# A change to a kernel

A Trainium2 kernel in raw Bass. Each change is traced through the code before it is run; then its result is given, and at the end why.

## The inputs

From the reference program:

~~~python
D_MODEL = 1024
BATCH = 1
SEQ = 512
DEPTH = 2
DEC_BATCH = 1
DEC_SEQ = 512
PAST_LEN = 128
N_MIXERS = 2
N_POOL_LAYERS = (DEPTH + 1) // 2
N_ATTN_LAYERS = DEPTH // 2
POOL_WINDOWS = (2, 4, 8, 16)
N_POOL_GROUPS = len(POOL_WINDOWS)
POOL_GROUP_DIM = D_MODEL // N_POOL_GROUPS
HEAD_DIM = 128
N_HEADS = D_MODEL // HEAD_DIM
N_KV_HEADS = 2
GQA_GROUP = N_HEADS // N_KV_HEADS
QKV_DIM = (N_HEADS + 2 * N_KV_HEADS) * HEAD_DIM
ROPE_AXIS_DIM = HEAD_DIM // 2
ROPE_THETA = 10000.0
GRID_W = 64
Q_BLOCK = 128
D_FF = int(math.ceil(8 * D_MODEL / 3 / 256) * 256)
EPS = 1e-6
kernel_name = "hybrid_pool_gqa_axialrope_encoder"
_drawn_inputs = setup_inputs
def setup_inputs(seed: int = 0) -> dict:
    key = jax.random.key(seed)
    ks = jax.random.split(key, 16)
    f32 = jnp.float32
    nrm = lambda k, shape, s: jax.random.normal(k, shape, f32) * s
    return {
        "x_prompt": nrm(ks[0], (BATCH, SEQ, D_MODEL), 1.0),
        "x_sample": nrm(ks[1], (DEC_BATCH, DEC_SEQ, D_MODEL), 1.0),
        "norm_mix": 1.0 + nrm(ks[2], (DEPTH, D_MODEL), 0.05),
        "norm_ffn": 1.0 + nrm(ks[3], (DEPTH, D_MODEL), 0.05),
        "pool_w": nrm(ks[4], (N_POOL_LAYERS, N_POOL_GROUPS, POOL_GROUP_DIM, POOL_GROUP_DIM), POOL_GROUP_DIM ** -0.5),
        "pool_b": nrm(ks[5], (N_POOL_LAYERS, N_POOL_GROUPS, POOL_GROUP_DIM), 0.02),
        "pool_scale": 1.0 + nrm(ks[6], (N_POOL_LAYERS, D_MODEL), 0.1),
        "attn_w_qkv": nrm(ks[7], (N_ATTN_LAYERS, D_MODEL, QKV_DIM), D_MODEL ** -0.5),
        "attn_q_gain": 1.0 + nrm(ks[8], (N_ATTN_LAYERS, HEAD_DIM), 0.05),
        "attn_k_gain": 1.0 + nrm(ks[9], (N_ATTN_LAYERS, HEAD_DIM), 0.05),
        "attn_w_o": nrm(ks[10], (N_ATTN_LAYERS, N_HEADS * HEAD_DIM, D_MODEL), (N_HEADS * HEAD_DIM) ** -0.5),
        "ffn_w_gate_up": nrm(ks[11], (DEPTH, D_MODEL, 2 * D_FF), D_MODEL ** -0.5),
        "ffn_w_down": nrm(ks[12], (DEPTH, D_FF, D_MODEL), D_FF ** -0.5),
    }
def setup_inputs(seed=0):
    import zlib
    import numpy as np
    out = dict(_drawn_inputs(seed))
    spreads = {}
    factors = {'attn_q_gain': 8.0, 'attn_k_gain': 8.0}
    for name, (base, spread) in spreads.items():
        noise = np.random.default_rng([zlib.crc32(name.encode()), seed]).standard_normal(out[name].shape)
        drawn = base * np.exp(spread * noise) if base else spread * noise
        out[name] = __import__('jax').numpy.asarray(drawn.astype(out[name].dtype))
    for name, factor in factors.items():
        out[name] = (out[name] * factor).astype(out[name].dtype)
    return out
~~~

## The kernel

This version passes the check below. Parts that the changes do not touch are left out, as marked.

~~~python
from contextlib import ExitStack
import concourse.bass as bass
from concourse import mybir
F32 = mybir.dt.float32
F32R = mybir.dt.float32r
ALU = mybir.AluOpType
ACT = mybir.ActivationFunctionType
AX = mybir.AxisListType
P = 128
D = 1024
KC = D // P
T = 512
NB = 2
DFF = 2816
NF = DFF // P
NPAIR = NF // 2
HEADS, KVH, HD = 8, 2, 128
EPS = 1e-6
WINDOWS = (2, 4, 8, 16)
NT = T // P
REACH = max(WINDOWS) // 2
BAND = P + 2 * REACH
UNIT = 1024
# ... lines 24 to 30 left out
BESIDE = {a: ("p", N_PLAIN + a) for a in range(1, 8)} | {a: ("w", a - 8) for a in range(8, 16)}
BESIDE[0] = ("v", 1)
RING_WO = 4
V_MIX, V_FFN, V_PB, V_PS, V_QG, V_KG = 0, 16, 32, 40, 48, 49
N_VEC = 50
V_BS = 50
# ... lines 37 to 41 left out
def build(nc, x_prompt, x_sample, norm_mix, norm_ffn, pool_w, pool_b, pool_scale, w_qkv, q_gain,
          k_gain, w_o, w_gu, w_down, rope_cos, rope_sin, band_tab, y_prompt, y_sample):
    with ExitStack() as ctx:
        base = (nc.sbuf_base + 31) // 32 * 32
        K = 1024
        def at(name, shape, dt, off):
            return nc.alloc_sbuf_tensor_at(name, shape, dt, offset=base + off)
        o_x, o_h, o_act, o_ring, o_raw, o_tmp, o_const = 0, 32 * K, 96 * K, 128 * K, 176 * K, 188 * K, 204 * K
        x = at("x", [P, KC, NB * T], F32, o_x)
        half_hi = [at(f"half_hi{i}", [P, KC, T], F32R, o_h + 32 * K * i) for i in range(2)]
        half_lo = [at(f"half_lo{i}", [P, KC, T], F32R, o_h + 32 * K * i + 16 * K) for i in range(2)]
        k_hi = at("k_hi", [P, KVH, NB * T], F32R, o_act)
        k_lo = at("k_lo", [P, KVH, NB * T], F32R, o_act + 8 * K)
        v_hi = at("v_hi", [P, KVH, NB * T // P, HD], F32R, o_act + 16 * K)
        v_lo = at("v_lo", [P, KVH, NB * T // P, HD], F32R, o_act + 24 * K)
        band = at("band", [P, len(WINDOWS), 3, BAND], F32, o_act + 16 * K)
        pw_hi = at("pw_hi", [P, 2, UNIT], F32R, o_act + 24 * K)
# ... lines 59 to 70 stand in the diff
        sq_ring = {1: [tmp[4], tmp[5], tmp[2], tmp[1]], 2: late[3:7], 3: [tmp[2]]}
        qg, rot, qsq, cos_t, sin_t = tmp[0:2], tmp[2:4], tmp[4:6], tmp[6], tmp[7]
        vec_in = at("vec_in", [N_VEC, P], F32, o_tmp)
        H = [{"B11": o_h, "B21": o_h + 16 * K, "T2": o_h + 32 * K, "B22": o_h + 48 * K},
             {"B11": o_h + 32 * K, "B21": o_h + 48 * K, "T2": o_h, "B22": o_h + 16 * K}]
        for layer in range(2):
            H[layer] |= {"T4": o_act, "T3": o_act + 16 * K, "T1": o_ring + 32 * K}
            H[layer] = {k: at(f"h{layer}_{k}", [P, 4, 2, T], F32R, off) for k, off in H[layer].items()}
        f_t4 = at("f_t4", [P, 4, 2, T], F32, o_act)
        f_t3 = at("f_t3", [P, 4, 2, T], F32, o_act + 16 * K)
        f_t2 = [at(f"f_t2_{layer}", [P, 4, 2, T], F32, o_h + (32 * K, 0)[layer]) for layer in range(2)]
        ring = at("ring", [P, 7, 2, T], F32R, o_ring)
        s_tmp = at("s_tmp", [P, 2, T], F32, o_ring + 28 * K)
        wd = {k: at(f"wd_{k}", [P, NPAIR, T], F32, o_h + 22 * K * i) for i, k in enumerate(("A11", "A12", "A21", "A22"))}
# ... lines 85 to 90 left out
        q_store = [at(f"q_store{b}", [P, HEADS, T], F32, o_ring + 16 * K * (1 + b)) for b in range(NB)]
        prob = at("prob", [P, 4, T], F32, o_h)
        pt_hi = at("pt_hi", [P, 4, T], F32R, o_h + 8192)
        qs_hi = at("qs_hi", [P, 2, T], F32R, o_h + 16384)
        qs_lo = at("qs_lo", [P, 2, T], F32R, o_h + 20480)
        qs_of = [(qs_hi[:, a % 2, :], qs_lo[:, a % 2, :]) for a in range(2 * HEADS)]
        qs_of[0] = tuple(v[:, 0, NT:2 * NT, :].rearrange("p t d -> p (t d)") for v in (v_hi, v_lo))
        pt_lo = at("pt_lo", [P, 4, T], F32R, o_h + 24576)
        o_hi0 = [at(f"o_hi0_{h}", [P, T], F32R, o_act + i * K) for h, i in enumerate((0, 8, 16, 24, 4, 12, 20, 28))]
        o_lo0 = at("o_lo0", [P, HEADS, T], F32R, o_ring + 16 * K)
        o_hi1, o_lo1 = at("o_hi1", [P, HEADS, T], F32R, o_h), at("o_lo1", [P, HEADS, T], F32R, o_h + 16384)
        o_hi = [[o_hi0[h][:, :] for h in range(HEADS)], [o_hi1[:, h, :] for h in range(HEADS)]]
        o_lo = [[o_lo0[:, h, :] for h in range(HEADS)], [o_lo1[:, h, :] for h in range(HEADS)]]
# ... lines 104 to 109 stand in the diff
        rinv = at("rinv", [P, 8], F32, o_const + 1600)
        epst = at("epst", [P, 2], F32, o_const + 1632)
        q_inv = at("q_inv", [P, NB * HEADS * T // P], F32, o_const + 1664)
        n_inv = at("n_inv", [P, NB * NT], F32, o_const + 1952)
        k_inv = at("k_inv", [P, NB * KVH * NT], F32, o_const + 1984)
        assert base + o_const + 2048 <= nc.sbuf_usable_end, (base + o_const, nc.sbuf_usable_end)
        bank = [ctx.enter_context(nc.psum_tensor(f"bank{i}", [P, T], F32)) for i in range(8)]
        b_gate, b_up, b_down = bank[0:2], bank[2:4], bank[4:8]
# ... lines 118 to 120 left out
        def sem(name):
            return ctx.enter_context(nc.semaphore(name))
        x_in = [sem(f"x_in{i}") for i in range(NB * NT)]
        vec_landed, band_in = sem("vec_landed"), [sem("band_in0"), sem("band_in1")]
# ... lines 125 to 132 stand in the diff
        n_sq, n_acc, n_add, n_ms, n_sqrt = sem("n_sq"), sem("n_acc"), sem("n_add"), sem("n_ms"), sem("n_sqrt")
        n_rstd, n_wide, n_stat = sem("n_rstd"), sem("n_wide"), sem("n_stat")
        n_full, n_hi, n_lo = sem("n_full"), sem("n_hi"), sem("n_lo")
        m_band, m_hi, m_lo, m_filled, m_x = sem("m_band"), sem("m_hi"), sem("m_lo"), sem("m_filled"), sem("m_x")
        fr_in = [sem(f"fr_in{i}") for i in range(RAW)]
        f_sum, f_hi, f_lo = sem("f_sum"), sem("f_hi"), sem("f_lo")
        h_full, h_t, h_tp, h_hi, h_lo = sem("h_full"), sem("h_t"), sem("h_tp"), sem("h_hi"), sem("h_lo")
        d_p = {k: sem(f"d_p{k}") for k in range(1, 8)}
        s_p1, s_p5, s_u2, s_g0, s_g1 = sem("s_p1"), sem("s_p5"), sem("s_u2"), sem("s_g0"), sem("s_g1")
        c11, c12, c22, act0, act1 = sem("c11"), sem("c12"), sem("c22"), sem("act0"), sem("act1")
        t_1, t_2, t_3, t_4 = sem("t_1"), sem("t_2"), sem("t_3"), sem("t_4")
        stored = {k: sem(f"stored_{k}") for k in D_ACT}
        wd_in = {k: [sem(f"wd_in_{k}_{i}") for i in range(NBLK // 2)] for k in wd}
        ab_in = [sem(f"ab_in{i}") for i in range(RAW)]
        s2_sum, w2_hi, w2_lo, a2_hi, a2_lo = sem("s2_sum"), sem("w2_hi"), sem("w2_lo"), sem("a2_hi"), sem("a2_lo")
        block_done, rows_done, rows_added = sem("block_done"), sem("rows_done"), sem("rows_added")
        proj_done, p_sq, p_gain, p_ms, p_sqrt = sem("proj_done"), sem("p_sq"), sem("p_gain"), sem("p_ms"), sem("p_sqrt")
        rot_in = [sem("rot_in0"), sem("rot_in1")]
        p_r, p_cos, p_sin, p_sum, p_fin, p_hi, p_done = (sem("p_r"), sem("p_cos"), sem("p_sin"), sem("p_sum"),
                                                        sem("p_fin"), sem("p_hi"), sem("p_done"))
        v_half = sem("v_half")
        v_filled, v_hi_done, v_lo_done, tables_in = sem("v_filled"), sem("v_hi_done"), sem("v_lo_done"), sem("tables_in")
        a_qhi, a_q, s_filled, a_max, a_exp = sem("a_qhi"), sem("a_q"), sem("s_filled"), sem("a_max"), sem("a_exp")
        a_rinv, a_prob, pt_filled, a_pthi, a_ptlo = sem("a_rinv"), sem("a_prob"), sem("pt_filled"), sem("a_pthi"), sem("a_ptlo")
        o_filled, o_copied = sem("o_filled"), sem("o_copied")
        p_wide, p_red = sem("p_wide"), sem("p_red")
        o0_hi, o0_split, o1_hi, o1_split = sem("o0_hi"), sem("o0_split"), sem("o1_hi"), sem("o1_split")
# ... lines 160 to 166 stand in the diff
            return i % 2 if i < A_WO + KC else (i - A_WO) % RING_WO
        def raw_of(i):
            return (i + RAW - 1) % RAW
        def q_of(h, b):
# ... lines 171 to 210 left out
        def unit_landed(eng, layer, i, gate):
            n = unit(layer, i, gate)
            eng.wait_ge(fr_in[n % RAW], 16 * (n // RAW + 1))
# ... lines 214 to 225 left out
        def block_over(eng, layer, k):
            q, jj = k // NBLK, k % NBLK
            if jj == NBLK - 1:
                eng.wait_ge(rows_done, 28 * layer + 4 * (q + 1))
            else:
                eng.wait_ge(block_done, 35 * layer + 5 * q + jj + 1)
        def s2_of(jj):
            n = min(2, NPAIR - 2 * jj)
            return s2_a[:, 2 * jj:2 * jj + n, :] if jj < 2 else s2_b[:, 2 * jj - 4:2 * jj - 4 + n, :]
        def y_copied(eng, u):
            eng.wait_ge(y_dve if u % 2 else y_act, u // 2 + 1)
# ... lines 237 to 243 stand in the diff
                prev = n - RAW - 2 * NF * layer
                c = prev // 2
                q.wait_ge(f_sum, 4 * (NF * layer + c + 1))
                if prev % 2:
# ... lines 248 to 251 left out
            q.dma_start(raw[:, n % RAW, :].rearrange("p (k f) -> p k f", k=KC),
# ... lines 253 to 256 left out
        def _(sp):
# ... lines 258 to 281 left out
            def store(layer, j, name, tile):
                sp.dma_start(act_d[layer, D_ACT.index(name), :, j, :], tile[:, :]).then_inc(stored[name], 16)
# ... lines 284 to 301 left out
            def load_wd(layer, name, jj):
                last = NF * (layer + 1)
# ... lines 304 to 312 left out
                two, half = int(name[2]) - 1, int(name[1]) - 1
# ... lines 314 to 373 left out
                    for name, jj in later[2 * (k - 3):2 * (k - 2)]:
                        load_wd(layer, name, jj)
            def load_x(b):
                for i in range(NT):
# ... lines 378 to 388 stand in the diff
                sp.wait_ge(p_gain, p + 1)
                for dst, src in ((0, 1), (1, 0), (2, 3), (3, 2)):
                    sp.dma_start(rot[p % 2][32 * dst:32 * dst + 32, :],
                                 qg[p % 2][32 * src:32 * src + 32, :]).then_inc(rot_in[p % 2], 16)
# ... lines 393 to 421 left out
            for h in range(2):
                y_copied(sp, 12 + 2 * h)
                y_copied(sp, 13 + 2 * h)
                cols = slice(T + 2 * P * h, T + 2 * P * (h + 1))
                sp.dma_start(last_cols[:, :, cols], yout[:, NT:2 * NT, cols]).then_inc(y_out, 16)
            sp.wait_ge(y_out, 16 * (2 * NT + 2))
        def wait_unit_used(eng, i):
            b, j = i // N_QKV, i % N_QKV
            if i >= NB * N_QKV:
                eng.wait_ge(wo_filled, i - NB * N_QKV + 1)
            elif j == VAL_UNIT[b]:
                eng.wait_ge(v_half, b + 1)
            elif j == VAL_UNIT[b] + 1:
                eng.wait_ge(v_filled, 2 * (b + 1))
            else:
                eng.wait_ge(proj_done, N_PROJ * b + (j if j < VAL_UNIT[b] else j - 2) + 1)
# ... lines 438 to 453 left out
        def _(pe):
            def product(out, parts, first, last, done=None):
                n = len(parts)
                for i, (w, m) in enumerate(parts):
                    ins = pe.matmul(out, w, m, start=first and i == 0, stop=last and i == n - 1)
                if done is not None:
                    ins.then_inc(done, 1)
            def three(whi, wlo, mhi, mlo):
                return [(whi, mhi), (whi, mlo), (wlo, mhi)]
            def w_chunk(i, k):
                return aw[:, slot(i), 0, k * P:(k + 1) * P], aw[:, slot(i), 1, k * P:(k + 1) * P]
            def columns(src, out, first):
                for i in range(NT):
                    ins = pe.matmul(out[:, i:i + 1], src[:, i * P:(i + 1) * P], ones[:, 0:1],
                                    start=first and i == 0, stop=True, skip_group_check=True)
                return ins
            def spread(cols, first, out):
                for i in range(NT):
                    ins = pe.transpose(out[:, i * P:(i + 1) * P],
                                       cols[:, first + i:first + i + 1].to_broadcast([P, P]), ident[:, :])
                return ins
            def sum_square(k, r, out):
# ... lines 476 to 479 left out
                ins = columns(sq_tile(k, r), out, k == 1 and c == 0)
                ins.then_inc(n_add, 1)
            def mean_square(k, b, out):
                pe.wait_ge(n_acc, acc_count(k, last_of(k, b)))
                return columns(stat[b], out, True)
            def wide(k, b, out):
# ... lines 486 to 491 stand in the diff
                    ins = pe.transpose(bank[c][:, i * P:(i + 1) * P], xin[0][:, i, c * P:(c + 1) * P], ident[:, :])
                    if i == NT - 1:
                        ins.then_inc(x_turned, 1)
# ... lines 495 to 500 stand in the diff
                        pe.wait_ge(x_in[NT + i], 16)
                for c in chunks:
                    if c < 4:
                        pe.wait_ge(m_x, 4 + c + 1)
# ... lines 505 to 586 stand in the diff
            pool(1, 3)
            turn_x([6])
            pool(1, 4)
            pool(1, 5)
            turn_x([7])
            mean_square(1, 0, bank[3]).then_inc(n_ms, 1)
            mix(1, 0, (0,))
            pool(1, 6)
            wide(1, 0, bank[3])
            mix(1, 0, (1,))
            mix(1, 1, (0,))
            mix(1, 1, (1,))
# ... lines 599 to 608 left out
            def gate_up(layer, i, k):
# ... lines 610 to 631 left out
                for j in range(4):
                    if i == 0:
                        pe.wait_ge(h_lo, 28 * layer + 4 * ("B11", "B21", "T1", "T2", "B22", "T3", "T4").index(moving) + j + 1)
                    whi, wlo = ring[:, p, 0, j * P:(j + 1) * P], ring[:, p, 1, j * P:(j + 1) * P]
                    for t, (w, m) in enumerate(three(whi, wlo, h[:, j, 0, :], h[:, j, 1, :])):
                        ins = pe.matmul(out[:, :], w, m, start=k in (1, 2, 5) and j == 0 and t == 0,
                                        stop=k in (2, 3, 4) and j == 3 and t == 2, skip_group_check=True)
                ins.then_inc(d_p[k], 1)
            def down_block(layer, k):
# ... lines 641 to 645 left out
                for f in range(n):
                    first = jj == 0 and f == 0
                    for m in range(4):
# ... lines 649 to 658 left out
                        for t, (w, h) in enumerate(three(whi, wlo, a2[:, s, f, 0, :], a2[:, s, f, 1, :])):
                            ins = pe.matmul(banks[m][:, :], w, h, start=q in (0, 1, 3) and first and t == 0,
# ... lines 661 to 665 left out
            def turn_y(u):
# ... lines 667 to 672 left out
                for c in range(4):
# ... lines 674 to 679 left out
                    ins = pe.transpose(bank[u % 4][:, c * P:(c + 1) * P], src, ident[:, :])
# ... lines 681 to 757 left out
            def head_square(p, out, bank_free):
# ... lines 759 to 763 left out
                for i in range(NT):
                    ins = pe.matmul(out[:, i:i + 1], qsq[p % 2][:, i * P:(i + 1) * P], ones[:, 0:1],
                                    start=True, stop=True)
                ins.then_inc(p_ms, 1)
            def head_turn(p, out):
# ... lines 769 to 775 left out
                for i in range(NT):
                    ins = pe.transpose(out[:, i * P:(i + 1) * P], qsq[p % 2][:, i * P:(i + 1) * P], ident[:, :])
# ... lines 778 to 781 left out
            def values(b, banks, quarter, tiles=None):
                half = quarter // 2
# ... lines 784 to 788 left out
                for t in range(2 * (quarter % 2), 2 * (quarter % 2) + 2) if tiles is None else tiles:
                    parts = []
# ... lines 791 to 797 left out
                    for i, (w, m) in enumerate(parts):
                        ins = pe.matmul(out, w, m, start=half == 0 and t % 2 == 0 and i == 0,
# ... lines 800 to 942 left out
        def _(act):
# ... lines 944 to 966 left out
            def root(k, b, src):
# ... lines 968 to 971 left out
                nc.scalar.activation(n_inv[:, NT * b:NT * (b + 1)], src[:, 0:NT], ACT.Sqrt, bias=epst[:, 0:1],
                                     scale=1.0 / D).then_inc(n_sqrt, 1)
# ... lines 974 to 1044 left out
            def snap_p5(layer, i):
# ... lines 1046 to 1053 left out
                nc.scalar.copy(act_tiles(layer, i)[2][:, :], bank_of(i)[2][:, :]).then_inc(s_p5, 1)
            def snap_u2(layer, i):
# ... lines 1056 to 1062 left out
                nc.scalar.copy(act_tiles(layer, i)[1][:, :], bank_of(i)[0][:, :]).then_inc(s_u2, 1)
# ... lines 1064 to 1072 left out
            def down_w_hi(layer, k):
# ... lines 1074 to 1097 left out
                nc.scalar.copy(w2[:, k % 3, 0:n, 0, :], src).then_inc(w2_hi, 1)
            def down_a_hi(layer, k):
                n, kk = blk_len(k), N_BLOCK * layer + k
                act.wait_ge(ab_in[kk % RAW], 16 * (kk // RAW + 1))
                nc.scalar.copy(a2[:, (k + 1) % 3, 0:n, 0, :], raw2[:, act_slot(layer, k), 0:n, :]).then_inc(a2_hi, 1)
# ... lines 1103 to 1105 left out
            for row, src in ((V_MIX, norm_mix.rearrange("l (c p) -> (l c) p", p=P)),
                             (V_FFN, norm_ffn.rearrange("l (c p) -> (l c) p", p=P)),
                             (V_PB, pool_b.rearrange("l g (c p) -> (l g c) p", p=P)),
                             (V_PS, pool_scale.rearrange("l (c p) -> (l c) p", p=P)),
                             (V_QG, q_gain), (V_KG, k_gain)):
                act.dma_start(vec_in[row:row + src.shape[0], :], src).then_inc(vec_landed, 16)
            act.wait_ge(eps_made, 2)
            nc.scalar.activation(n_inv[:, 0:1], epst[:, 0:1], ACT.Sqrt)
            def token_square(b, tiles=range(NT)):
                for i in tiles:
# ... lines 1116 to 1177 stand in the diff
            w_split(0, 0, G_A11)
            square(1, 4, x_mixed)
            square(1, 5, x_mixed)
            move_x(1, 1)
            pooled_hi(1, 0)
            pooled_hi(1, 1)
            square(1, 6, x_mixed)
            move_x(1, 2)
            pooled_hi(1, 2)
            square(1, 7, x_mixed)
            move_x(1, 3)
            pooled_hi(1, 3)
            move_x(1, 4)
# ... lines 1191 to 1331 left out
            def gain(p, src):
# ... lines 1333 to 1341 left out
                nc.scalar.activation(qg[p % 2][:, :], src[:, :], ACT.Copy,
                                     scale=vec[:, g:g + 1]).then_inc(p_gain, 1)
            def head_root(p, src):
                if p % N_PROJ < KVH:
                    act.wait_ge(p_ms, p + 1)
                    nc.scalar.activation(k_inv[:, key_cols(p)], src[:, 0:NT], ACT.Sqrt, bias=epst[:, 0:1],
                                         scale=1.0 / HD).then_inc(p_sqrt, 1)
                else:
                    act.wait_ge(p_red, p - KVH + 1)
                    nc.scalar.activation(q_inv[:, q_cols(p)], q_inv[:, q_cols(p)], ACT.Sqrt,
                                         bias=epst[:, 1:2]).then_inc(p_sqrt, 1)
            def late_root(half):
                p = N_PLAIN + 4 * half
                act.wait_ge(p_ms, p + 4)
                nc.scalar.activation(q_inv[:, slice(q_cols(p).start, q_cols(p + 3).stop)],
                                     b_side[1][:, 4 * NT * half:4 * NT * (half + 1)], ACT.Sqrt,
                                     bias=epst[:, 1:2]).then_inc(p_sqrt, 4)
# ... lines 1359 to 1397 left out
            def exps(a, tiles=range(4)):
                for i in tiles:
# ... lines 1400 to 1405 left out
                    nc.scalar.activation(prob[:, i, :], b_score[s % 2][:, :], ACT.Exp, bias=nmax[:, s % 8:s % 8 + 1], scale=-1.0,
                                         accum_out=rsum[:, s % 8:s % 8 + 1]).then_inc(a_exp, 1)
# ... lines 1408 to 1517 left out
        def _(dve):
# ... lines 1519 to 1522 left out
            def inverse(k, b):
                cols = n_inv[:, NT * b:NT * (b + 1)]
# ... lines 1525 to 1549 left out
            def b1_full(layer, c):
                g = GAIN[2 * layer + 1] + c
                if c < 4:
                    dve.wait_ge(n_wide, 4 * layer + 2)
                    scale = bank[5]
                else:
                    dve.wait_ge(n_stat, 4 * layer + 2)
                    scale = stat[1]
# ... lines 1558 to 1601 left out
            def w_split(layer, i, p, n=1):
# ... lines 1603 to 1615 left out
                if n == 2:
                    hi, lo = ring[:, p:p + 2, 0, :], ring[:, p:p + 2, 1, :]
                else:
                    hi, lo = ring[:, p, 0, :], ring[:, p, 1, :]
# ... lines 1620 to 1688 left out
            def down_w_lo(layer, k):
# ... lines 1690 to 1692 left out
                nc.vector.tensor_tensor(w2[:, k % 3, 0:n, 1, :], src, w2[:, k % 3, 0:n, 0, :].bitcast(F32),
                                        ALU.subtract).then_inc(w2_lo, 1)
            def down_a_lo(layer, k):
                s, n = (k + 1) % 3, blk_len(k)
                dve.wait_ge(a2_hi, N_BLOCK * layer + k + 1)
                nc.vector.tensor_tensor(a2[:, s, 0:n, 1, :], raw2[:, act_slot(layer, k), 0:n, :],
                                        a2[:, s, 0:n, 0, :].bitcast(F32), ALU.subtract).then_inc(a2_lo, 1)
# ... lines 1700 to 1702 left out
            def down_sum(layer, n):
# ... lines 1704 to 1708 left out
                part = blk(jj)
                if n < 12 and n % 2 == 0:
                    dve.wait_ge(w2_lo, N_BLOCK * layer + jj + 1)
                    dve.wait_ge(wd_in["A21"][jj // 2], 32 * (layer + 1))
                    nc.vector.tensor_tensor(wd["A11"][:, part, :], wd["A11"][:, part, :], wd["A21"][:, part, :],
                                            ALU.subtract).then_inc(s2_sum, 1)
# ... lines 1715 to 1722 left out
                elif n < 18:
                    nc.vector.tensor_tensor(wd["A21"][:, part, :], wd["A21"][:, part, :], wd["A22"][:, part, :],
                                            ALU.add).then_inc(s2_sum, 1)
                else:
                    dve.wait_ge(w2_lo, N_BLOCK * layer + NBLK + jj + 1)
                    dve.wait_ge(s2_sum, done + 2 * jj + 2)
                    nc.vector.tensor_tensor(wd["A12"][:, part, :], wd["A12"][:, part, :], s2_of(jj), ALU.subtract
                                            ).then_inc(s2_sum, 1)
            def add_rows(layer, q):
                for m in range(4):
                    dve.wait_ge(rows_done, 28 * layer + 4 * q + m + 1)
                    b, c = ((1, 0), (1, 0), (0, 0), (0, 4), (0, 4), (0, 0), (1, 4))[q]
                    xc = x[:, c + m, tok(b)]
                    nc.vector.tensor_tensor(xc, d_bank[0 if q in (0, 2, 4, 6) else 1][m][:, :], xc, ALU.add
                                            ).then_inc(rows_added, 1)
            def token_inverse(n, first, last):
                dve.wait_ge(t_root, n + 1)
                cols = tok_rms[:, first:last]
                nc.vector.reciprocal(cols, cols).then_inc(t_inv, 1)
# ... lines 1742 to 1820 stand in the diff
            pooled_lo(1, 4)
            inverse(1, 0)
            add_mixed(1, 0)
            pooled_lo(1, 5)
            b0_full(0, 0)
            add_mixed(1, 1)
            b0_full(0, 1)
            add_mixed(1, 2)
            pooled_lo(1, 6)
            add_mixed(1, 3)
            b0_full(0, 2)
            pooled_lo(1, 7)
# ... lines 1833 to 2001 left out
            def rope(p):
# ... lines 2003 to 2008 left out
                if j < KVH:
# ... lines 2010 to 2012 left out
                    scale = b_side[0] if p == 1 else b_up[0]
# ... lines 2014 to 2072 left out
            def add_wo(w):
                dve.wait_ge(wo_filled, w + 1)
                xc = x[:, w % KC, tok(w // KC)]
# ... lines 2076 to 2100 left out
            for a in range(16):
                kind, n = BESIDE[a]
# ... lines 2103 to 2155 left out
            for h in range(4, HEADS):
                dve.wait_ge(o1_hi, h + 1)
                nc.vector.tensor_tensor(o_lo[1][h], q_of(h, 1), o_hi[1][h].bitcast(F32),
                                        ALU.subtract).then_inc(o1_split, 1)
# ... lines 2160 to 2182 left out
            def copy_y(u):
                dve.wait_ge(y_turned, u + 1)
                if u < 8:
                    nc.vector.tensor_copy(yout[:, u // 2, T:D], bank[u % 4][:, :]).then_inc(y_dve, 1)
# ... lines 2187 to 2206 left out
        def _(pool):
            nc.gpsimd.memset(ident[:, :], 0.0).then_inc(ident_made, 1)
            pool.wait_ge(ident_made, 1)
            nc.gpsimd.affine_select(out=ident[:, :], in_=ident[:, :], compare_op=ALU.not_equal, fill=1.0,
                                    base=0, pattern=[[-1, P]], channel_multiplier=1).then_inc(ident_made, 1)
# ... lines 2212 to 2217 stand in the diff
                    return
                i = acc_count(k, r)
                pool.wait_ge(n_sq, 16 * (k - 1) + r + 1)
                if i >= 2:
                    pool.wait_ge(n_acc, i - 1)
                nc.gpsimd.tensor_tensor(out=stat[b][:, :], in0=stat[b][:, :], in1=sqr[i % 2][:, :],
                                        op=ALU.add).then_inc(n_acc, 1)
            def block_sums_13(layer, i):
# ... lines 2226 to 2229 left out
                nc.gpsimd.tensor_tensor(out=up[:, 0:T], in0=up[:, 0:T], in1=gate[:, 0:T], op=ALU.subtract
# ... lines 2231 to 2256 left out
            def times_cos(p):
                pool.wait_ge(rot_in[p % 2], 64 * (p // 2 + 1))
                nc.gpsimd.tensor_tensor(out=qg[p % 2][:, :], in0=qg[p % 2][:, :], in1=cos_t[:, :],
                                        op=ALU.mult).then_inc(p_cos, 1)
# ... lines 2261 to 2263 left out
            def split_q(a):
# ... lines 2265 to 2274 left out
                hi, lo = qs_of[a]
                nc.gpsimd.tensor_scalar(hi, src, 1.0, 0.0, ALU.mult, ALU.add).then_inc(a_qhi, 1)
                pool.wait_ge(a_qhi, a + 1)
                nc.gpsimd.tensor_tensor(out=lo, in0=src, in1=hi.bitcast(F32),
                                        op=ALU.subtract).then_inc(a_q, 1)
# ... lines 2280 to 2284 left out
            for a in range(16):
                if a + 2 < 16:
                    split_q(a + 2)
                kind, n = BESIDE[a]
# ... lines 2289 to 2305 left out
def tables():
# ... lines 2307 to 2316 left out
    band = np.zeros((P, len(WINDOWS), 3, BAND), np.float32)
    for g, w in enumerate(WINDOWS):
        for kind, i in enumerate((0, 1, NT - 1)):
            first = max(i * P - REACH, 0)
            for tt in range(first, min((i + 1) * P + REACH, T)):
                lo, hi = max(tt - w // 2, 0), min(tt + w // 2, T)
# ... lines 2323 to 2329 left out
def kernel(**inputs):
# ... lines 2331 to 2335 left out
    cos, sin, band = tables()
# ... lines 2337 to 2345 left out
~~~

## The check

Each version is built for the chip and then run in the instruction-level simulator with its race detector on. The run must end, and the outputs must be finite and agree with the reference within bounds. A version can fail by a data race, a semaphore race, a deadlock, NaN or inf, wrong values, a read of memory that it has not written, or a refusal by the build. The simulator fills memory that was never written with NaN and refuses most reads of bytes that still belong to an earlier tile.

## Change 1, to the kernel above

~~~diff
--- before.py
+++ after.py
@@ -59,12 +59,13 @@
         pw_lo = at("pw_lo", [P, 2, UNIT], F32R, o_ring + 8 * K)
         aw = at("aw", [P, RING_WO, 2, UNIT], F32R, o_ring)
         raw = at("raw", [P, RAW, UNIT], F32, o_raw)
-        xin = [at("xin0", [P, NT, D], F32, o_h + 32 * K), at("xin1", [P, NT, D], F32, o_act)]
-        xrms = [[at("xrms0_0", [P, 2, D], F32, o_h + 48 * K), at("xrms0_1", [P, 2, D], F32, o_h + 56 * K)],
-                [at("xrms1_0", [P, 2, D], F32, o_ring + 32 * K), at("xrms1_1", [P, 2, D], F32, o_ring + 40 * K)]]
+        xin = [at("xin0", [P, NT, D], F32, o_h + 32 * K), at("xin1", [P, NT, D], F32, o_h + 64 * K)]
+        xrms = at("xrms", [P, NT, D], F32, o_h + 48 * K)
+        sband = at("sband", [P, NT, len(WINDOWS), BAND], F32, o_h + 80 * K)
         yout = at("yout", [P, NB * NT, D], F32, o_h)
         tmp = [at(f"tmp{i}", [P, T], F32, o_tmp + i * T * 4) for i in range(8)]
         scrap = at("scrap", [P, D], F32, o_tmp + 4 * T * 4)
+        scrap_dve = at("scrap_dve", [P, T], F32, o_tmp + 6 * T * 4)
         full, sqr, stat = tmp[2:4], tmp[4:6], tmp[6:8]
         late = [at(f"late{i}", [P, T], F32, o_act + i * K) for i in (2, 6, 10, 14, 18, 22, 26)]
         full_of, stat_of = {0: full, 1: late[0:2]}, {0: stat[0], 1: late[2]}
@@ -104,6 +105,7 @@
         ident = at("ident", [P, P], F32, o_const)
         ones = at("ones", [P, P], F32, o_const + 512)
         vec = at("vec", [P, 64], F32, o_const + 1024)
+        rest_ms = vec[:, 60:61]
         tok_rms = at("tok_rms", [P, NB * NT], F32, o_const + 1280)
         nmax = at("nmax", [P, 8], F32, o_const + 1536)
         rsum = at("rsum", [P, 8], F32, o_const + 1568)
@@ -125,8 +127,9 @@
         ident_made, ones_made, eps_made = sem("ident_made"), sem("ones_made"), sem("eps_made")
         vec_turned, vec_ready = sem("vec_turned"), sem("vec_ready")
         t_sq, t_root, t_inv, t_norm = sem("t_sq"), sem("t_root"), sem("t_inv"), sem("t_norm")
+        t_rest, t_band = sem("t_rest"), sem("t_band")
         x_turned, x_moved, x_moved_dve = sem("x_turned"), sem("x_moved"), sem("x_moved_dve")
-        pw_in = [sem(f"pw_in{i}") for i in range(2)]
+        pw_in = [sem(f"pw_in{i}") for i in range(3)]
         pw_hi_done, pw_lo_done = sem("pw_hi_done"), sem("pw_lo_done")
         raw_in = [sem(f"raw_in{i}") for i in range(RAW)]
         w_hi, w_lo = sem("w_hi"), sem("w_lo")
@@ -160,7 +163,19 @@
         wo_filled, wo_added = sem("wo_filled"), sem("wo_added")
         y_turned, y_act, y_dve, y_out = sem("y_turned"), sem("y_act"), sem("y_dve"), sem("y_out")
         block = ctx.enter_context(nc.Block())
-        MOVED_ACT = 6
+        BY_ACT, BY_DVE = (0, 1, 2, 3, 5), (4, 6, 7)
+        MOVED_ACT = len(BY_ACT)
+        def moved(eng, c):
+            if c in BY_ACT:
+                eng.wait_ge(x_moved, BY_ACT.index(c) + 1)
+            else:
+                eng.wait_ge(x_moved_dve, BY_DVE.index(c) + 1)
+        def turned_bank(c):
+            return bank[min(c, 4)] if c < 5 else bank[3]
+        def pool_bank(q):
+            return bank[5 + q] if q < 3 else bank[q % 3]
+        def mix_bank(q):
+            return b_down[(q + 1) % 4]
         def tok(b):
             return slice(b * T, (b + 1) * T)
         def slot(i):
@@ -237,7 +252,7 @@
         def load_gu(q, layer, i, gate):
             n = unit(layer, i, gate)
             if layer == 0 and n < 2:
-                q.wait_ge(pw_lo_done, 4 * (n + 1))
+                q.wait_ge(pw_lo_done, 2 * (n + 1))
             elif layer == 1 and i < 2 and (i, gate) != (1, 1):
                 q.wait_ge(w_lo, N_ATT)
             elif n >= RAW:
@@ -378,11 +393,13 @@
                     sp.dma_start(xin[b][:, i, :], (x_prompt, x_sample)[b][0][i * P:(i + 1) * P, :]
                                  ).then_inc(x_in[NT * b + i], 16)
             load_x(0)
-            for i in range(2):
-                sp.dma_start(band[:, 2 * i:2 * i + 2, :, :], band_tab[:, 2 * i:2 * i + 2]).then_inc(band_in[i], 16)
-                sp.dma_start(raw[:, i, :].rearrange("p (g k e) -> p g k e", g=2, k=2),
-                             pool_w[0, 2 * i:2 * i + 2].rearrange("g (k p) e -> p g k e", p=P)
-                             ).then_inc(pw_in[i], 16)
+            sp.dma_start(band[:, 0:2, :, :], band_tab[:, 0:2]).then_inc(band_in[0], 16)
+            for g in range(2):
+                sp.dma_start(raw[:, 0, g * T:(g + 1) * T].rearrange("p (k e) -> p k e", k=2),
+                             pool_w[0, g].rearrange("(k p) e -> p k e", p=P)).then_inc(pw_in[g], 16)
+            sp.dma_start(band[:, 2:4, :, :], band_tab[:, 2:4]).then_inc(band_in[1], 16)
+            sp.dma_start(raw[:, 1, :].rearrange("p (g k e) -> p g k e", g=2, k=2),
+                         pool_w[0, 2:4].rearrange("g (k p) e -> p g k e", p=P)).then_inc(pw_in[2], 16)
             load_x(1)
             load_ffn(0)
             def rotate(p):
@@ -486,6 +503,8 @@
                 pe.wait_ge(n_rstd, 2 * (k - 1) + b + 1)
                 spread(n_inv, NT * b, out).then_inc(n_wide, 1)
             pe.wait_ge(ident_made, 2)
+            for _ in range(11):
+                pe.transpose(bank[KC - 1][:, 0:P], ident[:, :], ident[:, :])
             def turn_rows(i, chunks):
                 pe.wait_ge(x_in[i], 16)
                 for c in chunks:
@@ -495,6 +514,11 @@
             def turn_vec():
                 pe.wait_ge(vec_landed, 6 * 16)
                 pe.transpose(bank[KC - 1][:, 0:N_VEC], vec_in[:, :], ident[0:N_VEC, 0:N_VEC]).then_inc(vec_turned, 1)
+            def turn_late(c):
+                moved(pe, 3 if c == 5 else c - 1)
+                for i in range(NT):
+                    ins = pe.transpose(turned_bank(c)[:, i * P:(i + 1) * P], xin[0][:, i, c * P:(c + 1) * P], ident[:, :])
+                ins.then_inc(x_turned, 1)
             def turn_x(chunks):
                 if chunks[0] == 0:
                     for i in range(NT):
@@ -505,82 +529,86 @@
                     else:
                         pe.wait_ge(x_moved, MOVED_ACT + c - 3)
                     for i in range(NT):
-                        ins = pe.transpose(b_down[c % 4][:, i * P:(i + 1) * P], xin[1][:, i, c * P:(c + 1) * P],
+                        ins = pe.transpose(mix_bank(c)[:, i * P:(i + 1) * P], xin[1][:, i, c * P:(c + 1) * P],
                                            ident[:, :])
                     ins.then_inc(x_turned, 1)
             def pool_tile(b, c, i):
                 q = KC * b + c
                 first, last = max(i * P - REACH, 0), min((i + 1) * P + REACH, T)
                 kind = 0 if i == 0 else 2 if i == NT - 1 else 1
-                return pe.matmul(bank[q % 3][:, first:last], xrms[b][i // 2][:, i % 2, c * P:(c + 1) * P],
-                                 band[:, c // 2, kind, 0:last - first], start=i == 0, stop=i == NT - 1,
+                rows, taps = (xin[1], sband[:, i, c // 2, :]) if b else (xrms, band[:, c // 2, kind, :])
+                return pe.matmul(pool_bank(q)[:, first:last], rows[:, i, c * P:(c + 1) * P], taps[:, 0:last - first], start=i == 0, stop=i == NT - 1,
                                  skip_group_check=True)
             def pool(b, c):
                 q = KC * b + c
-                pe.wait_ge(m_lo, q - 2)
+                if 3 <= q < 6:
+                    moved(pe, q - 3)
+                else:
+                    pe.wait_ge(m_lo, q - 2)
                 if q == 4:
                     pe.wait_ge(band_in[1], 16)
+                    pe.wait_ge(t_norm, 2 * NT)
+                elif q == KC + 4:
+                    pe.wait_ge(t_band, 2 * NT)
                 for i in range(NT):
-                    if c == 0:
-                        pe.wait_ge(t_norm, NT * b + i + 1)
+                    if q == KC:
+                        pe.wait_ge(t_band, i + 1)
                     ins = pool_tile(b, c, i)
                 ins.then_inc(m_band, 1)
             def pool_first():
                 pe.wait_ge(band_in[0], 16)
+                pe.wait_ge(vec_ready, 1)
                 for i in range(NT):
                     pe.wait_ge(t_norm, i + 1)
                     for c in range(3):
-                        if i == 0:
-                            pe.wait_ge(x_moved, c + 1)
                         ins = pool_tile(0, c, i)
                         if i == NT - 1:
                             ins.then_inc(m_band, 1)
             def mix(b, g, ms=(0, 1)):
-                pe.wait_ge(pw_lo_done, 2 * g + 2)
-                pe.wait_ge(m_lo, KC * b + 2 * g + 2)
+                pe.wait_ge(pw_lo_done, g + 1)
                 for m in ms:
                     q, t = KC * b + 2 * g + m, 4 + 2 * g + m
                     if g >= 2:
                         pe.wait_ge(m_x, q - 3)
-                    elif b == 0 and t >= MOVED_ACT:
-                        pe.wait_ge(x_moved_dve, t - MOVED_ACT + 1)
-                    else:
-                        pe.wait_ge(x_moved, MOVED_ACT * b + t + 1)
-                    parts = []
+                    elif b == 1:
+                        pe.wait_ge(x_moved, MOVED_ACT + t + 1)
+                    elif q == 3:
+                        moved(pe, 4)
                     for k in range(2):
+                        pe.wait_ge(m_lo, KC * b + 2 * g + k + 1)
                         lo = (g % 2) * 512 + k * 256 + m * P
                         s = g // 2
-                        parts += three(pw_hi[:, s, lo:lo + P], pw_lo[:, s, lo:lo + P],
-                                       half_hi[b][:, 2 * g + k, :], half_lo[b][:, 2 * g + k, :])
-                    product(b_down[q % 4][:, :], parts, True, True, m_filled)
+                        product(mix_bank(q)[:, :], three(pw_hi[:, s, lo:lo + P], pw_lo[:, s, lo:lo + P],
+                                                         half_hi[b][:, 2 * g + k, :], half_lo[b][:, 2 * g + k, :]),
+                                k == 0, k == 1, m_filled if k == 1 else None)
             for i in range(2):
-                turn_rows(i, range(KC - 1))
+                turn_rows(i, range(5))
             turn_vec()
-            turn_rows(2, range(KC - 1))
-            pe.wait_ge(vec_ready, 1)
-            for i in range(3):
-                turn_rows(i, (KC - 1,))
-            turn_rows(3, range(KC))
+            for i in range(2, NT):
+                turn_rows(i, range(5))
             pool_first()
             pool(0, 3)
             mix(0, 0, (0,))
             mix(0, 0, (1,))
             pool(0, 4)
+            mix(0, 1, (0,))
             pool(0, 5)
-            mix(0, 1, (0,))
             mix(0, 1, (1,))
+            turn_late(5)
             pool(0, 6)
             mix(0, 2, (0,))
             pool(0, 7)
+            turn_late(6)
             mix(0, 2, (1,))
             mix(0, 3, (0,))
+            turn_late(7)
             turn_x([0])
             mix(0, 3, (1,))
             turn_x([1])
+            turn_x([2])
             pool(1, 0)
             pool(1, 1)
             pool(1, 2)
-            turn_x([2])
             turn_x([3])
             turn_x([4])
             turn_x([5])
@@ -1116,62 +1144,62 @@
                     act.wait_ge(x_in[NT * b + i], 16)
                     if NT * b + i > 0:
                         act.wait_ge(t_sq, NT * b + i)
-                    nc.scalar.activation(scrap[:, :], xin[b][:, i, :], ACT.Square,
+                    n = T if NT * b + i == NT - 1 else D
+                    nc.scalar.activation(scrap[:, 0:n], xin[b][:, i, 0:n], ACT.Square,
                                          accum_out=tok_rms[:, NT * b + i:NT * b + i + 1]).then_inc(t_sq, 1)
             def token_root(first, last):
                 act.wait_ge(t_sq, last)
                 cols = tok_rms[:, first:last]
-                nc.scalar.activation(cols, cols, ACT.Sqrt, bias=epst[:, 0:1], scale=1.0 / D).then_inc(t_root, 1)
+                if last == NT:
+                    act.wait_ge(t_rest, 2)
+                nc.scalar.activation(cols, cols, ACT.Sqrt, bias=rest_ms if last == NT else epst[:, 0:1],
+                                     scale=1.0 / D).then_inc(t_root, 1)
             def move_x(b, c):
                 act.wait_ge(x_turned, KC * b + c + 1)
-                src = b_down[c % 4] if b else bank[c]
+                src = mix_bank(c) if b else turned_bank(c)
                 nc.scalar.activation(x[:, c, tok(b)], src[:, :], ACT.Identity,
                                      bias=vec[:, V_BS + c:V_BS + c + 1]).then_inc(x_moved, 1)
             def pooled_hi(b, c):
                 q = KC * b + c
                 act.wait_ge(m_band, q + 1)
-                nc.scalar.copy(half_hi[b][:, c, :], bank[q % 3][:, :]).then_inc(m_hi, 1)
+                nc.scalar.activation(half_hi[b][:, c, :], pool_bank(q)[:, :], ACT.Copy,
+                                     scale=vec[:, V_MIX + c:V_MIX + c + 1]).then_inc(m_hi, 1)
             def x_mixed(c, b):
                 act.wait_ge(m_x, KC * b + c + 1)
-            def gained_hi(u, j):
-                act.wait_ge(pw_in[u], 16)
-                part = slice(256 * j, 256 * (j + 1))
-                nc.scalar.activation(pw_hi[:, u, part], raw[:, u, part], ACT.Copy,
-                                     scale=vec[:, V_MIX + 4 * u + j:V_MIX + 4 * u + j + 1]).then_inc(pw_hi_done, 1)
+            def pw_split_hi(g):
+                act.wait_ge(pw_in[min(g, 2)], 16)
+                part = slice((g % 2) * T, (g % 2 + 1) * T)
+                nc.scalar.copy(pw_hi[:, g // 2, part], raw[:, g // 2, part]).then_inc(pw_hi_done, 1)
             token_square(0, (0, 1))
             token_root(0, 2)
-            token_square(0, (2, 3))
-            token_root(2, NT)
+            token_square(0, (2,))
+            token_root(2, 3)
+            token_square(0, (3,))
+            token_root(3, NT)
             act.wait_ge(vec_ready, 2)
             move_x(0, 0)
-            move_x(0, 1)
-            move_x(0, 2)
-            move_x(0, 3)
-            gained_hi(0, 0)
-            move_x(0, 4)
-            move_x(0, 5)
+            pw_split_hi(0)
             pooled_hi(0, 0)
             pooled_hi(0, 1)
-            gained_hi(0, 1)
-            gained_hi(0, 2)
+            pw_split_hi(1)
             pooled_hi(0, 2)
-            gained_hi(0, 3)
+            move_x(0, 1)
+            pooled_hi(0, 3)
+            move_x(0, 2)
+            pooled_hi(0, 4)
+            pw_split_hi(2)
+            pooled_hi(0, 5)
+            move_x(0, 3)
             token_square(1, (0,))
-            pooled_hi(0, 3)
-            gained_hi(1, 0)
-            gained_hi(1, 1)
+            pw_split_hi(3)
+            pooled_hi(0, 6)
+            move_x(0, 5)
             token_square(1, (1,))
-            pooled_hi(0, 4)
-            gained_hi(1, 2)
-            token_square(1, (2,))
-            pooled_hi(0, 5)
-            token_square(1, (3,))
-            gained_hi(1, 3)
+            pooled_hi(0, 7)
+            token_square(1, (2, 3))
             token_root(NT, 2 * NT)
             square(1, 0, x_mixed)
             square(1, 1, x_mixed)
-            pooled_hi(0, 6)
-            pooled_hi(0, 7)
             square(1, 2, x_mixed)
             square(1, 3, x_mixed)
             move_x(1, 0)
@@ -1742,79 +1770,85 @@
             def pooled_lo(b, c):
                 q = KC * b + c
                 dve.wait_ge(m_hi, q + 1)
-                nc.vector.tensor_tensor(half_lo[b][:, c, :], bank[q % 3][:, :], half_hi[b][:, c, :].bitcast(F32),
-                                        ALU.subtract).then_inc(m_lo, 1)
+                nc.vector.scalar_tensor_tensor(half_lo[b][:, c, :], pool_bank(q)[:, :], vec[:, V_MIX + c:V_MIX + c + 1],
+                                               half_hi[b][:, c, :].bitcast(F32), ALU.mult, ALU.subtract).then_inc(m_lo, 1)
             def add_mixed(b, c):
                 q = KC * b + c
                 dve.wait_ge(m_filled, q + 1)
                 xc = x[:, c, tok(b)]
-                nc.vector.scalar_tensor_tensor(xc, b_down[q % 4][:, :], vec[:, V_PS + c:V_PS + c + 1], xc,
+                if b == 0:
+                    moved(dve, c)
+                nc.vector.scalar_tensor_tensor(xc, mix_bank(q)[:, :], vec[:, V_PS + c:V_PS + c + 1], xc,
                                                ALU.mult, ALU.add).then_inc(m_x, 1)
-            def token_norm(b, i):
-                if b == 0 and i % 2 == 0:
-                    dve.wait_ge(t_inv, i // 2 + 1)
-                elif i == 0:
-                    dve.wait_ge(t_inv, 3)
-                nc.vector.tensor_scalar(xrms[b][i // 2][:, i % 2, :], xin[b][:, i, :],
-                                        tok_rms[:, NT * b + i:NT * b + i + 1], None, ALU.mult).then_inc(t_norm, 1)
-            def gained_lo(u, j):
-                dve.wait_ge(pw_hi_done, 4 * u + j + 1)
-                part = slice(256 * j, 256 * (j + 1))
-                nc.vector.scalar_tensor_tensor(
-                    pw_lo[:, u, part], raw[:, u, part], vec[:, V_MIX + 4 * u + j:V_MIX + 4 * u + j + 1],
-                    pw_hi[:, u, part].bitcast(F32), ALU.mult, ALU.subtract).then_inc(pw_lo_done, 1)
+            def rest_square():
+                dve.wait_ge(x_in[NT - 1], 16)
+                xt = xin[0][:, NT - 1, T:D]
+                nc.vector.scalar_tensor_tensor(scrap_dve[:, :], xt, 1.0 / D, xt, ALU.mult, ALU.mult,
+                                               accum_out=vec[:, 62:63]).then_inc(t_rest, 1)
+                dve.wait_ge(t_rest, 1)
+                nc.vector.tensor_scalar(rest_ms, rest_ms, EPS, None, ALU.add).then_inc(t_rest, 1)
+            def token_norm(i, half):
+                dve.wait_ge(t_inv, max(i, 1))
+                cols = slice(half * T, (half + 1) * T)
+                nc.vector.tensor_scalar(xrms[:, i, cols], xin[0][:, i, cols], tok_rms[:, i:i + 1], None, ALU.mult
+                                        ).then_inc(t_norm, 1)
+            def scale_band(i, half):
+                dve.wait_ge(t_inv, 4)
+                kind = 0 if i == 0 else 2 if i == NT - 1 else 1
+                dve.wait_ge(band_in[half], 16)
+                nc.vector.tensor_scalar(sband[:, i, 2 * half:2 * half + 2, :], band[:, 2 * half:2 * half + 2, kind, :],
+                                        tok_rms[:, NT + i:NT + i + 1], None, ALU.mult).then_inc(t_band, 1)
             def move_x(c):
                 dve.wait_ge(x_turned, c + 1)
-                nc.vector.tensor_scalar(x[:, c, tok(0)], bank[c][:, :], vec[:, V_BS + c:V_BS + c + 1], None,
+                nc.vector.tensor_scalar(x[:, c, tok(0)], turned_bank(c)[:, :], vec[:, V_BS + c:V_BS + c + 1], None,
                                         ALU.add).then_inc(x_moved_dve, 1)
+            token_inverse(0, 0, 2)
+            token_norm(0, 0)
             dve.wait_ge(vec_turned, 1)
             nc.vector.tensor_copy(vec[:, 0:N_VEC], bank[KC - 1][:, 0:N_VEC]).then_inc(vec_ready, 1)
             dve.wait_ge(vec_ready, 1)
             nc.vector.tensor_tensor(vec[:, V_BS:V_BS + KC], vec[:, V_PB:V_PB + KC], vec[:, V_PS:V_PS + KC],
                                     ALU.mult).then_inc(vec_ready, 1)
-            nc.vector.tensor_scalar(vec[:, V_KG:V_KG + 1], vec[:, V_KG:V_KG + 1], -1.0, None,
-                                    ALU.mult).then_inc(vec_ready, 1)
-            token_inverse(0, 0, 2)
-            token_norm(0, 0)
+            token_norm(1, 0)
+            rest_square()
+            token_inverse(1, 2, 3)
+            token_norm(2, 0)
+            token_inverse(2, 3, NT)
+            token_norm(3, 0)
             token_norm(0, 1)
-            token_inverse(1, 2, NT)
-            token_norm(0, 2)
-            token_norm(0, 3)
-            dve.wait_ge(vec_ready, 2)
-            move_x(6)
-            move_x(7)
+            token_norm(1, 1)
+            token_norm(2, 1)
             pooled_lo(0, 0)
-            gained_lo(0, 0)
-            gained_lo(0, 1)
             pooled_lo(0, 1)
+            token_norm(3, 1)
             pooled_lo(0, 2)
-            gained_lo(0, 2)
-            gained_lo(0, 3)
             add_mixed(0, 0)
             pooled_lo(0, 3)
-            gained_lo(1, 0)
+            dve.wait_ge(vec_ready, 2)
+            move_x(4)
             add_mixed(0, 1)
-            gained_lo(1, 1)
             pooled_lo(0, 4)
-            gained_lo(1, 2)
+            pooled_lo(0, 5)
             add_mixed(0, 2)
-            pooled_lo(0, 5)
             add_mixed(0, 3)
-            token_inverse(2, NT, 2 * NT)
-            gained_lo(1, 3)
-            token_norm(1, 0)
             pooled_lo(0, 6)
+            add_mixed(0, 4)
             pooled_lo(0, 7)
-            add_mixed(0, 4)
-            token_norm(1, 1)
+            move_x(6)
             add_mixed(0, 5)
-            token_norm(1, 2)
-            token_norm(1, 3)
+            token_inverse(3, NT, 2 * NT)
+            for i in range(NT):
+                scale_band(i, 0)
+            move_x(7)
             add_mixed(0, 6)
+            for i in range(NT):
+                scale_band(i, 1)
             add_mixed(0, 7)
             pooled_lo(1, 0)
             pooled_lo(1, 1)
             pooled_lo(1, 2)
+            nc.vector.tensor_scalar(vec[:, V_KG:V_KG + 1], vec[:, V_KG:V_KG + 1], -1.0, None,
+                                    ALU.mult).then_inc(vec_ready, 1)
             pooled_lo(1, 3)
             w_split(0, 0, G_A11)
             w_split(0, 0, G_A22)
@@ -2212,6 +2246,13 @@
             nc.gpsimd.memset(ones[:, :], 1.0).then_inc(ones_made, 1)
             nc.gpsimd.memset(epst[:, 0:1], EPS).then_inc(eps_made, 1)
             nc.gpsimd.memset(epst[:, 1:2], EPS * HD).then_inc(eps_made, 1)
+            def pw_split_lo(g):
+                pool.wait_ge(pw_hi_done, g + 1)
+                part = slice((g % 2) * T, (g % 2 + 1) * T)
+                nc.gpsimd.tensor_tensor(out=pw_lo[:, g // 2, part], in0=raw[:, g // 2, part],
+                                        in1=pw_hi[:, g // 2, part].bitcast(F32), op=ALU.subtract).then_inc(pw_lo_done, 1)
+            for g in range(4):
+                pw_split_lo(g)
             def add_squares(k, r):
                 c, b = SEQ[k][r]
                 if c == HEAD[k][b] or (c, b) in DIRECT[k]:
~~~

### Trace

1. The hunks in order.
 - Buffers: `xin[1]` is respelled as `o_h + 64 * K`; `xrms` becomes one [P,4,1024] tile at `o_h + 48 * K`; `sband` is new at `o_h + 80 * K`; `scrap_dve` is new at tmp6.
 - Constants: `rest_ms = vec[:, 60:61]`.
 - Semaphores: `t_rest`, `t_band`, and a third `pw_in`.
 - Helpers: `BY_ACT`/`BY_DVE`, `moved`, `turned_bank`, `pool_bank`, `mix_bank`.
 - `load_gu` waits `pw_lo_done` 2(n+1) instead of 4(n+1).
 - SP loads pool_w in three DMAs with the second band load between them.
 - PE: 11 warm-up transposes into bank 7, `turn_late`, new banks and waits in `pool` and `mix`, and a new order.
 - ACT: half square for tile 3, `bias=rest_ms`, gain moved into `pooled_hi`, `pw_split_hi`.
 - DVE: `rest_square`, split `token_norm`, `scale_band`, gained `pooled_lo`, V_KG negation moved later.
 - Pool: `pw_split_lo`.

2. Buffers. With o_h = 32K, `xin[0]` is 64K to 80K, `xrms` is 80K to 96K, and `xin[1]` is 96K to 112K, which is its old place. `sband` is 4·4·144·4 = 9216 bytes at 32K+80K = 112K. `band` sits at `o_act + 16 * K` = 112K with 4·3·144·4 = 6912 bytes. Do these two share bytes? Yes, they start at the same byte. `pw_hi` at 120K holds 8K, and `sband` ends at 121K, so it overlaps that too. Step 7 takes this up.

3. `scrap_dve` is tmp6, 2 KiB after `scrap` (tmp4 and tmp5), so the ACT and DVE scraps are disjoint.

4. `rest_ms`. Token tile 3 is squared by ACT over columns 0 to 511 only. The other half is in `rest_square`: `scalar_tensor_tensor(scrap_dve, xt, 1.0 / D, xt, ..., accum_out=vec[:, 62:63]).then_inc(t_rest, 1)`. Then `dve.wait_ge(t_rest, 1)` and `tensor_scalar(rest_ms, rest_ms, EPS, None, ALU.add)`. The sum goes to column 62, but the add reads column 60. Who writes column 60 before this? `vec_in` fills 0 to N_VEC-1 = 49. V_BS = 50 with KC = 8 fills 50 to 57. The V_KG negation touches column 49 only. No printed line writes column 60, and its bytes o_const+1264 to 1267 lie inside `vec` alone: `ones` ends at 1024 and `tok_rms` begins at 1280. The name `rest_ms` is new, so unchanged unseen lines cannot use it. The read therefore takes never-written bytes, filled with NaN.

5. Consequence. ACT `token_root(3, NT)` waits `t_rest` 2 and uses `bias=rest_ms`. A ScalarE activation computes func(scale·in + bias), as the Trainium skill's ScalarE page states, so NaN would enter column 3 of `tok_rms`, then `xrms[:, 3, :]`, then the pooled sums. The semaphore order is complete (1 then 2), so this occurs on every schedule.

6. Is that point reached without an earlier hang? ACT squares tiles 0 and 1, and `token_root(0, 2)` gives t_root 1. DVE `token_inverse(0, 0, 2)` gives t_inv 1; `token_norm(0, 0)` needs max(0,1) = 1. `vec_turned` comes from PE after rows 0 and 1, with no wait on DVE. `rest_square` then waits only `x_in[3]`. Nothing blocks it. The DVE operands are legal SBUF tensors on full partitions.

7. The overlap. In 576-byte slots, `band` group g kind k is slot 3g+k, and `sband` tile i group g is slot 4i+g. `scale_band(0, 0)` writes slots 0 and 1. `scale_band(1, 0)` reads kind 1 of groups 0 and 1, slots 1 and 4. Slot 1 was just overwritten, so the second batch item's taps would be wrong. Does the PE still read `band` then? `scale_band` follows DVE `move_x(6)`, which waits x_turned 7, incremented after `pool(0, 7)`; that closes the PE side. The overlap fault stands, but it comes much later than step 4.
 The top of `sband`, slots 14 and 15, covers bytes 8064 to 9215, so from byte 8192 it writes into `pw_hi` columns 0 to 255, group 0 of the pool weights, which `mix(1, 0)` reads later. That is a second later fault.

8. PSUM banks. The first pools use banks 5, 6, 7; bank 7 is released by `pe.wait_ge(vec_ready, 1)`. Pools q = 3, 4, 5 use banks 0, 1, 2 after `moved` 0, 1, 2. For q = 6, bank 0 waits m_lo 4, and q = 7 waits m_lo 5, each the previous user's last read. Mix q = 0 uses bank 5 after m_lo 1; q = 3 uses bank 4 after `moved(pe, 4)`. Late turns use bank 3: chunk 5 after `moved` 3, chunk 6 after `moved` 5, chunk 7 after `moved` 6. These close.

9. Counts. `x_moved` increments in order 0,1,2,3,5, then batch 1, matching MOVED_ACT = 5; `x_moved_dve` in order 4,6,7. x_turned is 5 after the rows, then 6, 7, 8. t_norm totals 8 and `pool(0, 4)` waits 8, whose last, `token_norm(3, 1)`, precedes `pooled_lo(0, 2)`. t_band totals 8; q = 8 waits 1 to 4 and q = 12 waits 8.

10. Progress. `pool(0, 5)` needs `move_x(0, 2)`, issued after `pooled_hi(0, 3)`, whose pool is earlier. `mix(0, 3, (0,))` needs m_lo 8, and DVE reaches it after `add_mixed(0, 4)`, m_filled 5, which PE gave earlier. No cycle appears.

11. Pool weights. `pw_split_lo(g)` waits `pw_hi_done` g+1; raw slots 0 and 1 are released at pw_lo_done 2 and 4, matching `load_gu`. GpSimd touches SBUF only here.

12. Ranking. The read of column 60 is certain, needs no particular timing, and comes early, before the overlapped `scale_band`. The forecast is a read of never-written memory, with NaN as its spread, ahead of the later overlap faults.

Verdict before the run: it reads memory that it has not written, or goes out of bounds (chance of passing: 2 in 100).

### Result

The version read memory that it had not written, or went out of bounds.

~~~text
RuntimeError: Attempt to read data for sbuf tensor vec_135 (id: 92) accessed memory that's uninitialized
~~~

## Trying a fix

Step 4: `vec_135` is `vec`, whose column 60 (`rest_ms`) `rest_square` reads after `accum_out` filled column 62; the sum must land in `rest_ms`. Step 7's overlap of `sband` with `band` and `pw_hi` needs mending too: the old second `xrms` place, `o_ring + 32 * K`, is vacant.

~~~diff
--- before.py
+++ after.py
@@ -62,5 +62,5 @@
         xin = [at("xin0", [P, NT, D], F32, o_h + 32 * K), at("xin1", [P, NT, D], F32, o_h + 64 * K)]
         xrms = at("xrms", [P, NT, D], F32, o_h + 48 * K)
-        sband = at("sband", [P, NT, len(WINDOWS), BAND], F32, o_h + 80 * K)
+        sband = at("sband", [P, NT, len(WINDOWS), BAND], F32, o_ring + 32 * K)
         yout = at("yout", [P, NB * NT, D], F32, o_h)
         tmp = [at(f"tmp{i}", [P, T], F32, o_tmp + i * T * 4) for i in range(8)]
@@ -1785,5 +1785,5 @@
                 xt = xin[0][:, NT - 1, T:D]
                 nc.vector.scalar_tensor_tensor(scrap_dve[:, :], xt, 1.0 / D, xt, ALU.mult, ALU.mult,
-                                               accum_out=vec[:, 62:63]).then_inc(t_rest, 1)
+                                               accum_out=rest_ms).then_inc(t_rest, 1)
                 dve.wait_ge(t_rest, 1)
                 nc.vector.tensor_scalar(rest_ms, rest_ms, EPS, None, ALU.add).then_inc(t_rest, 1)
~~~

The sum now reaches the column that the add and `bias=rest_ms` read, with `t_rest` ordering all three. `sband` takes 9216 of the 16384 bytes that the old `xrms` held there until `pool(1, 7)`, clear of `pw_lo`, so later `T1` writes likely keep their order. The remaining risk is an unseen early user of that place, or a race in the new PE order that the first fault hid. Chance of passing: 86 in 100.

The patched version passed the check.

The run confirms that the patched version passes in the simulator; it was not run on a chip. The patch cures the fault: the half-row sum now reaches the add and the `Sqrt` bias. It adds no wait and gives up no part of the change. The move of `sband` was not tested alone, so no run shows its need or the harm of the old overlap; both rest on the printed lines. That the place is free until the `T1` writes rests on left-out lines.

## Why change 1 failed

The deciding rule comes from the check: a read such as that of this DVE `tensor_scalar`, of bytes that no instruction wrote, is refused, and a wait such as `t_rest` 1 orders two instructions but puts no value in another column. Before the change, `token_square` on ACT squared each whole row into its own `tok_rms` column and `token_root` took its bias from `epst`, so no second sum cell existed.

A chip would be harmed too, by the code alone: it would add EPS to whatever the column held, drop the true half-row sum and normalise tile 3 wrongly (not run).

The trace in hindsight. The forecast was right, and step 4 decided it. Step 3 gives a wrong distance: `scrap_dve` does not lie 2 KiB after `scrap`. It begins where `scrap` ends, 4 KiB after its start, and 2 KiB is its own size. The two are still disjoint, as the step concludes.

The result bears out step 4 on unseen writers of that column: the message names `vec`, and the only access to `vec` that the patched version changes is this `accum_out`. It does not show the two faults of step 7, the `sband` overlaps with `band` and with `pw_hi`. The patched version lacks both, since `sband` moved into the ring area, from 160K to 169K, in the same try.

To carry over. When a change splits a reduction and names its result cell, check that `accum_out` and the name read next are the same columns, because a semaphore between them orders the instructions but moves no value.
